# A change to a kernel

A Trainium2 kernel in Tile. Each change is traced through the code before it is run; then its result is given, and at the end why.

## The inputs

From the reference program:

~~~python
D_MODEL = 2048
BATCH = 1
SEQ = 256
DEPTH = 1
PLE_DIM = 256
D_FF = 5632
DIFF_HEADS = 8
DIFF_HEAD_DIM = 64
DIFF_V_DIM = 2 * DIFF_HEAD_DIM
DIFF_WIDTH = DIFF_HEADS * 2 * DIFF_HEAD_DIM
HGRN_HEADS = 8
HGRN_K = 128
HGRN_V = 128
HGRN_WIDTH = HGRN_HEADS * HGRN_K
HGRN_CHUNK = 64
Q_BLOCK = 128
REL_BUCKETS = 32
REL_MAX_DIST = 128
N_IN = 3 * DIFF_WIDTH + 4 * HGRN_WIDTH + 2 * D_MODEL
EPS = 1e-6
kernel_name = "hybrid_diffattn_hgrn2_macaron_block"
_drawn_inputs = setup_inputs
def setup_inputs(seed: int = 0) -> dict:
    key = jax.random.key(seed)
    ks = jax.random.split(key, 32)
    def nrm(k, shape, scale):
        return jax.random.normal(k, shape, jnp.float32) * scale
    def gain(k, shape):
        return 1.0 + 0.1 * jax.random.normal(k, shape, jnp.float32)
    L = DEPTH
    return {
        'x': nrm(ks[0], (BATCH, SEQ, D_MODEL), 1.0),
        'p': nrm(ks[1], (L, BATCH, SEQ, PLE_DIM), 1.0),
        'ffn1_norm': gain(ks[2], (L, D_MODEL)),
        'ffn1_w_gate': nrm(ks[3], (L, D_MODEL, D_FF), D_MODEL ** -0.5),
        'ffn1_w_up': nrm(ks[4], (L, D_MODEL, D_FF), D_MODEL ** -0.5),
        'ffn1_w_down': nrm(ks[5], (L, D_FF, D_MODEL), D_FF ** -0.5),
        'mix_norm': gain(ks[6], (L, D_MODEL)),
        'w_in': nrm(ks[7], (L, D_MODEL, N_IN), D_MODEL ** -0.5),
        'q_norm': gain(ks[8], (L, DIFF_HEAD_DIM)),
        'k_norm': gain(ks[9], (L, DIFF_HEAD_DIM)),
        'lambda_q1': nrm(ks[10], (L, DIFF_HEAD_DIM), 0.1),
        'lambda_k1': nrm(ks[11], (L, DIFF_HEAD_DIM), 0.1),
        'lambda_q2': nrm(ks[12], (L, DIFF_HEAD_DIM), 0.1),
        'lambda_k2': nrm(ks[13], (L, DIFF_HEAD_DIM), 0.1),
        'diff_subln': gain(ks[14], (L, DIFF_V_DIM)),
        'rel_bias': nrm(ks[15], (REL_BUCKETS, DIFF_HEADS), 0.5),
        'hgrn_lb_logits': nrm(ks[16], (L + 1, HGRN_WIDTH), 0.5),
        'hgrn_norm': gain(ks[17], (L, HGRN_V)),
        'w_branch_a': nrm(ks[18], (L, DIFF_WIDTH, D_MODEL), DIFF_WIDTH ** -0.5),
        'w_branch_b': nrm(ks[19], (L, HGRN_WIDTH, D_MODEL), HGRN_WIDTH ** -0.5),
        'w_out': nrm(ks[20], (L, D_MODEL, D_MODEL), D_MODEL ** -0.5),
        'ffn2_norm': gain(ks[21], (L, D_MODEL)),
        'ffn2_w_gate': nrm(ks[22], (L, D_MODEL, D_FF), D_MODEL ** -0.5),
        'ffn2_w_up': nrm(ks[23], (L, D_MODEL, D_FF), D_MODEL ** -0.5),
        'ffn2_w_down': nrm(ks[24], (L, D_FF, D_MODEL), D_FF ** -0.5),
        'ple_gate_norm': gain(ks[25], (L, D_MODEL)),
        'w_ple_gate': nrm(ks[26], (L, D_MODEL, D_MODEL), D_MODEL ** -0.5),
        'w_ple_proj': nrm(ks[27], (L, PLE_DIM, D_MODEL), PLE_DIM ** -0.5),
        'ple_post_norm': gain(ks[28], (L, D_MODEL)),
    }
def setup_inputs(seed=0):
    import zlib
    import numpy as np
    out = dict(_drawn_inputs(seed))
    spreads = {}
    factors = {'lambda_q1': 200.0,
     'hgrn_lb_logits': 3.654,
     'ple_gate_norm': 3.434,
     'lambda_q2': 60.696,
     'lambda_k2': 26.336}
    for name, (base, spread) in spreads.items():
        noise = np.random.default_rng([zlib.crc32(name.encode()), seed]).standard_normal(out[name].shape)
        drawn = base * np.exp(spread * noise) if base else spread * noise
        out[name] = __import__('jax').numpy.asarray(drawn.astype(out[name].dtype))
    for name, factor in factors.items():
        out[name] = (out[name] * factor).astype(out[name].dtype)
    return out
~~~

## The kernel

This version passes the check below. Parts that the changes do not touch are left out, as marked.

~~~python
import math
from contextlib import ExitStack
import numpy as np
import concourse.bass as bass
import concourse.tile as tile
from concourse import mybir
from concourse._compat import with_exitstack
F32 = mybir.dt.float32
F32R = mybir.dt.float32r
BF16 = mybir.dt.bfloat16
I32 = mybir.dt.int32
AF = mybir.ActivationFunctionType
ALU = mybir.AluOpType
AX = mybir.AxisListType
PSUM = bass.MemoryType.PSUM
DRAM = bass.MemoryType.DRAM
P = 128
SEQ = 256
NT = SEQ // P
D = 2048
KD = D // P
DFF = 5632
NH = 8
HD = 64
VD = 128
PLE = 256
NB = 512
HALF = NB // 2
EPS = 1e-6
BUCKETS = 32
MAX_DIST = 128
NEG = -1e30
LAMBDA_INIT = 0.8 - 0.6 * math.exp(-0.3 * 0)
TOEP = 384
LEVELS = [1, 2, 4, 8, 16, 32, 64]
G_FFN1, G_MIX, G_FFN2, G_PLE = range(4)
S_Q, S_K, S_SUB, S_HG = range(4)
AHEAD = 3
WARM = 10
BANK = {"P2": "C11", "P1": "C12", "P7": "C22", "P6": "C12", "P5": "C12", "P4": "C21", "P3": "C12"}
SEVEN_LATE = ["P7", "P1", "P6", "P5", "P2", "P4", "P3"]
LEADS = {0: 5, 2: 3, 4: 2}
APART = {**BANK, "P1": "U", "P6": "U", "P5": "U"}
SEVEN = ["P2", "P1", "P7", "P6", "P5", "P4", "P3"]
KS = 4
FPARTS = [(0, 6), (6, 14), (14, 22)]
@with_exitstack
def block_kernel(ctx: ExitStack, tc: tile.TileContext, a: dict, out: bass.AP):
    nc = tc.nc
    ctx.enter_context(tc.manual_schedule())
    base = ctx.enter_context(tc.tile_pool(name="base", bufs=1))
    wp = ctx.enter_context(tc.tile_pool(name="wp", bufs=4))
    psA = ctx.enter_context(tc.tile_pool(name="psA", bufs=4, space=PSUM))
    psT = ctx.enter_context(tc.tile_pool(name="psT", bufs=2, space=PSUM))
    psM = ctx.enter_context(tc.tile_pool(name="psM", bufs=2, space=PSUM))
    dr = ctx.enter_context(tc.tile_pool(name="dr", bufs=1, space=DRAM))
    uid = [0]
    def T(pool, shape, tag, dt=F32, **kw):
        uid[0] += 1
        return pool.tile(shape, dt, tag=tag, name=f"{tag}_{uid[0]}", **kw)
    def tcol(tt):
        return slice(tt * P, (tt + 1) * P)
    def ccol(c):
        return slice(c * NB, (c + 1) * NB)
    plan = []
    def add(w, chunks, groups):
        plan.extend((w, c, g) for c in chunks for g in range(groups))
    KG, HG = KD // 2, NH // 2
    MIX = ["q0", "k0", "v0", "q1", "k1", "v1", "i0", "i1", "a0", "f0", "o0", "f1", "o1", "g0", "g1", "a1", "a2", "a3"]
    FIRST = {"q": 0, "k": 2, "v": 4, "o": 6, "f": 8, "i": 10, "g": 12, "a": 14, "b": 18}
    def add_pair(w, c, g0, g1, lead=None):
        seven = [(w, c, f"{p}@{g0}") for p in (SEVEN if lead is None else SEVEN_LATE)]
        plain = [(w, cc, g) for cc in (c, c + 1) for g in range(g0 + KS // 2, g1)]
        order = plain[: lead or 0]
        for p, g in zip(seven, plain[lead or 0 :]):
            order += [p, g]
        plan.extend(order + plain[(lead or 0) + len(seven) :])
    def add_ffn(gu, down):
        for c0, c1 in FPARTS:
            for c in range(c0, c1, 2):
                add_pair(gu, c, 0, KG, LEADS.get(c))
            for c in range(0, D // NB, 2):
                add_pair(down, c, c0, c1, None if c1 - c0 > len(SEVEN) else 0)
    add_ffn("gu1", "down1")
    for m in MIX:
        add("w_in", [FIRST[m[0]] + int(m[1])], KG)
    add("w_a", range(4), HG)
    for c in range(4):
        add("w_in", [FIRST["b"] + c], KG)
        add("w_b", [c], HG)
    add("w_out", range(4), KG)
    add_ffn("gu2", "down2")
    for c in (0, 1):
        add("w_pg", [c], KG)
        add("w_pp", [2 * c, 2 * c + 1], 1)
    add("w_pg", [2, 3], KG)
    at = [0]
    ready = {}
    before_prep = {}
    fpool = [None]
    sraw = {}
    PLACE = {"B11": (0, 0), "B12": (1, 0), "B21": (0, 1), "B22": (1, 1)}
    def load_four(w, c, g0, names):
        r = sraw.setdefault((w, c, g0), {"done": set()})
        for name in names:
            r[name] = T(fpool[0], [P, 2, NB], "four", bufs=4)
            nc.sync.dma_start(r[name], a[w][c + PLACE[name][0], g0 + PLACE[name][1]])
    def is_seven(g):
        return isinstance(g, str)
    def prep_seven(n):
        w, c, g = plan[n]
        p, g0 = g.split("@")
        r = sraw[w, c, int(g0)]
        def halve(src):
            sh = T(fpool[0], [P, 2, NB], "sh", F32R, bufs=2)
            sl = T(fpool[0], [P, 2, NB], "sl", F32R, bufs=2)
            split(sh, sl, src)
            ready[n] = (sh, sl)
        def minus(dst, x, y):
            nc.vector.tensor_tensor(dst, x, y, op=ALU.subtract)
        if "T3" not in r:
            r["T3"] = T(fpool[0], [P, 2, NB], "sum")
            minus(r["T3"], r["B22"], r["B12"])
        if p == "P2":
            halve(r["B21"])
        elif p == "P1":
            halve(r["B11"])
            minus(r["B12"], r["B12"], r["B11"])
        elif p == "P7":
            halve(r["T3"])
        elif p == "P6":
            halve(r["T2"])
        elif p == "P5":
            halve(r["B12"])
            minus(r["T2"], r["B21"], r["T2"])
        elif p == "P4":
            halve(r["T2"])
        else:
            halve(r["B22"])
        r["done"].add(p)
        if "T2" not in r and {"P1", "P7"} <= r["done"]:
            r["T2"] = T(fpool[0], [P, 2, NB], "sum")
            minus(r["T2"], r["B22"], r["B12"])
    def prep(n):
        if n >= len(plan):
            return
        if n in before_prep:
            for do in before_prep[n]:
                do()
        w, c, g = plan[n]
        if is_seven(g):
            prep_seven(n)
            return
        raw = T(wp, [P, 2, NB], "raw", bufs=5)
        wh = T(wp, [P, 2, NB], "wh", F32R)
        wl = T(wp, [P, 2, NB], "wl", F32R)
        parts = [slice(0, 1), slice(1, 2)] if n == 0 else [slice(0, 2)]
        for ks in parts:
            nc.sync.dma_start(raw[:, ks, :], a[w][c, g][:, ks, :])
        for ks in parts:
            nc.scalar.copy(wh[:, ks, :], raw[:, ks, :])
            nc.vector.tensor_tensor(wl[:, ks, :], raw[:, ks, :], wh[:, ks, :].bitcast(F32), op=ALU.subtract)
        ready[n] = (wh, wl)
    tasks = []
    owed = [False]
    def spawn(task):
        alive = next(task, "end") != "end"
        if owed[0]:
            advance()
        if alive:
            tasks.append(task)
    def advance():
        owed[0] = False
        for t in list(tasks):
            if next(t, "end") == "end":
                tasks.remove(t)
    def drain():
        while tasks:
            advance()
    WHOLE = slice(0, NB)
    def three(dst, hi, lo, wh, wl, first, last, again=False):
        nc.tensor.matmul(dst, hi, wh, start=first, stop=False, skip_group_check=again)
        nc.tensor.matmul(dst, hi, wl, start=False, stop=False, skip_group_check=again)
        nc.tensor.matmul(dst, lo, wh, start=False, stop=last, skip_group_check=again)
    def group(n, act, first, last, dsts):
        AH, AL, k0 = act[:3]
        wh, wl = ready[n]
        for k2 in range(2):
            kt = 2 * plan[n][2] + k2
            for dst, tt, cols in dsts:
                hi, lo = AH[:, kt - k0, tcol(tt)], AL[:, kt - k0, tcol(tt)]
                three(dst, hi, lo, wh[:, k2, cols], wl[:, k2, cols], first and k2 == 0, last and k2 == 1)
    def begin(item):
        n = at[0]
        assert plan[n] == item, (plan[n], item)
        if owed[0]:
            advance()
        prep(n + AHEAD)
        at[0] += 1
        owed[0] = True
        return n
    def stream(w, c, groups, act, dsts, held=0, g0=0):
        for g in range(g0, g0 + groups - held):
            n = begin((w, c, g))
            group(n, act, g == g0, g == g0 + groups - 1, dsts)
            if g < g0 + groups - 1:
                advance()
    def pair(w, c, act, count, copies, done, bank_of):
        banks, opened, left = {}, set(), {}
        home = {"U": (psM, "ms")}
        AH, AL, k0, ZH, ZL = act
        def banks_of(item):
            _, cc, g = item
            if is_seven(g):
                return [bank_of[g[:2]]]
            return ["C11", "C21"] if cc == c else ["C12", "C22"]
        items = plan[at[0] : at[0] + count]
        for item in items:
            for b in banks_of(item):
                left[b] = left.get(b, 0) + 1
        for item in items:
            n = begin(item)
            _, cc, g = item
            wh, wl = ready[n]
            for tt, b in enumerate(banks_of(item)):
                if b not in banks:
                    pool, tag = home.get(b, (psA, "acc"))
                    banks[b] = T(pool, [P, NB], tag)
                left[b] -= 1
            names = banks_of(item)
            last = {b: left[b] == 0 or is_seven(g) and g[:2] in copies for b in names}
            for k2 in range(2):
                for tt, b in enumerate(names):
                    if is_seven(g):
                        z = int(g[1]) - 1
                        hi, lo = ZH[:, z, k2, :], ZL[:, z, k2, :]
                    else:
                        hi, lo = (t[:, 2 * g + k2 - k0, tcol(tt)] for t in (AH, AL))
                    three(
                        banks[b], hi, lo, wh[:, k2, :], wl[:, k2, :],
                        b not in opened, last[b] and k2 == 1, b in ("C12", "C22", "U"),
                    )
                    opened.add(b)
            if is_seven(g) and g[:2] in copies:
                copies[g[:2]](banks[names[0]])
            for both in (("C11", "C21"), ("C12", "C22")):
                if any(b in names for b in both) and all(left[b] == 0 for b in both):
                    spawn(done[both](*[banks[b] for b in both]))
                    break
            else:
                advance()
    def product(w, c, groups, act, g0=0):
        acc = [T(psA, [P, NB], "acc") for _ in range(NT)]
        stream(w, c, groups, act, [(acc[tt], tt, WHOLE) for tt in range(NT)], g0=g0)
        return acc
    def last_product(w, c, groups, act):
        dsts = [(T(psA, [P, NB], "acc"), 0, WHOLE)]
        for cols in (slice(0, HALF), slice(HALF, NB)):
            dsts.append((T(psM, [P, NB], "ms")[:, :HALF], 1, cols))
        stream(w, c, groups, act, dsts, AHEAD)
        for d in dsts:
            for i in range(AHEAD):
                group(at[0] + i, act, False, i == AHEAD - 1, [d])
            yield d
    def split(H, L, src, gain=None):
        if gain is None:
            nc.scalar.copy(H, src)
            nc.vector.tensor_tensor(L, src, H.bitcast(F32), op=ALU.subtract)
        else:
            nc.scalar.activation(H, src, AF.Copy, scale=gain)
            nc.vector.scalar_tensor_tensor(L, src, gain, H.bitcast(F32), op0=ALU.mult, op1=ALU.subtract)
    def inv_rms(ss, n, count, tag):
        m = T(base, [P, n], tag + "m", bufs=2)
        nc.vector.tensor_scalar(m, ss, 1.0 / count, EPS, op0=ALU.mult, op1=ALU.add)
        r = T(base, [P, n], tag + "r", bufs=4)
        nc.gpsimd.tensor_tensor(r, m, neghalf[:, :n], op=ALU.pow)
        return r
    def row_rms(ss4):
        ss = T(base, [P, NT], "ss", bufs=2)
        nc.vector.tensor_reduce(ss, ss4, axis=AX.X, op=ALU.add)
        return inv_rms(ss, NT, D, "row")
    def square_sum(dst, src):
        junk = T(base, [P, NB], "junk", bufs=2)
        nc.scalar.activation(junk, src, AF.Square, accum_out=dst)
    def two_k_tiles(src_of, H, L, kt, gain=None):
        tp = T(psT, [P, 2, SEQ], "tp")
        for i in range(2):
            for tt in range(NT):
                nc.tensor.transpose(tp[:, i, tcol(tt)], src_of(tt, kt + i), ident)
        if gain is None:
            split(H[:, kt : kt + 2, :], L[:, kt : kt + 2, :], tp)
        else:
            for i in range(2):
                split(H[:, kt + i, :], L[:, kt + i, :], tp[:, i, :], gain[:, kt + i : kt + i + 1])
    def transposes(src, n=4, order=None):
        tp = T(psT, [P, 4, P], "tp")
        for i in range(n):
            nc.tensor.transpose(tp[:, i, :], src[:, i * P : (i + 1) * P], ident if order is None else order)
        return tp
    def new_act(seven=False):
        Z = len(SEVEN) * 2 * P
        flat = [T(base, [P, Z + (KD - KS) * SEQ], n, F32R) for n in ("AH", "AL")]
        if not seven:
            return (*[f[:, : KD * SEQ].rearrange("p (k n) -> p k n", n=SEQ) for f in flat], 0)
        rest = [f[:, Z:].rearrange("p (k n) -> p k n", n=SEQ) for f in flat]
        return (*rest, KS, *[f[:, :Z].rearrange("p (z k n) -> p z k n", k=2, n=P) for f in flat])
    def seven_inputs(act, lo, hi, only=None):
        A = {"A11": lo[:, :, tcol(0)], "A21": lo[:, :, tcol(1)], "A12": hi[:, :, tcol(0)], "A22": hi[:, :, tcol(1)]}
        def operand(p, src):
            split(act[3][:, int(p[1]) - 1], act[4][:, int(p[1]) - 1], src)
        def combined(p, name, x, y, op):
            A[name] = T(base, [P, 2, P], "comb", bufs=2)
            nc.vector.tensor_tensor(A[name], A[x], A[y], op=op)
            operand(p, A[name])
        combined("P7", "S3", "A11", "A21", ALU.subtract)
        operand("P1", A["A11"])
        yield
        combined("P5", "S1", "A21", "A22", ALU.add)
        combined("P6", "S2", "S1", "A11", ALU.subtract)
        yield
        operand("P2", A["A12"])
        combined("P3", "S4", "A12", "S2", ALU.subtract)
        operand("P4", A["A22"])
    def scaled_pair(src, gain):
        dst = T(base, [P, 2, SEQ], "xs", bufs=2)
        for i in range(2):
            nc.scalar.activation(dst[:, i, :], src[:, i, :], AF.Copy, scale=gain[:, i : i + 1])
        return dst
    def new_ss4():
        return T(base, [P, NT, 4], "ss4", bufs=2)
    def add_to_x(acc, c, scale, more):
        for tt in range(NT):
            for src in (acc[tt], more[tt]):
                if src is not None:
                    nc.vector.scalar_tensor_tensor(
                        x[:, tt, ccol(c)], src, scale, x[:, tt, ccol(c)], op0=ALU.mult, op1=ALU.add
                    )
    def residual(acc, c, scale, ss4, act, gain, done=None, more=(None, None)):
        add_to_x(acc, c, scale, more)
        for tt in range(NT):
            square_sum(ss4[:, tt, c : c + 1], x[:, tt, ccol(c)])
        yield
        if c == 0 and act[2]:
            both = []
            for k in (0, 2):
                tp = T(psT, [P, 2, SEQ], "tp")
                for i in range(2):
                    for tt in range(NT):
                        nc.tensor.transpose(tp[:, i, tcol(tt)], x[:, tt, (k + i) * P : (k + i + 1) * P], ident)
                both.append(scaled_pair(tp, gain[:, k : k + 2]))
                yield
            yield from seven_inputs(act, *both)
            return
        for k in (0, 2):
            two_k_tiles(
                lambda tt, i: x[:, tt, (i + act[2]) * P : (i + act[2] + 1) * P],
                act[0], act[1], 4 * c + k - act[2], gain[:, act[2] :],
            )
            if k == 0:
                yield
        if done is not None:
            done(row_rms(ss4))
    def residual_part(acc, c, scale, more):
        add_to_x(acc, c, scale, more)
        yield
    rs = [None]
    def set_rs(r):
        rs[0] = r
    def ffn(gu, down, act, gain_next):
        with tc.tile_pool(name=gu, bufs=1) as fp:
            fpool[0] = fp
            asked = set()
            for n in range(at[0], len(plan)):
                w, c, g = plan[n]
                if w not in (gu, down) or not is_seven(g):
                    continue
                p, g0 = g.split("@")
                if (w, c, g0) in asked:
                    continue
                asked.add((w, c, g0))
                names = ["B22", "B12", "B11", "B21"] if p == "P7" else ["B21", "B22", "B12", "B11"]
                when = [n - 3] * 4 if w == down or c else [n - 2, n - 1, n + 1, n + 2]
                for m, name in zip(when, names):
                    before_prep.setdefault(m, []).append(
                        lambda w=w, c=c, g0=int(g0), name=name: load_four(w, c, g0, [name])
                    )
            nact = ss4 = None
            Z = len(SEVEN) * 2 * P
            for part, (c0, c1) in enumerate(FPARTS):
                flat = [T(fp, [P, Z + (2 * (FPARTS[-1][1] - FPARTS[-1][0]) - KS) * SEQ], n, F32R) for n in ("hH", "hL")]
                hH, hL = (f[:, Z:].rearrange("p (k n) -> p k n", n=SEQ) for f in flat)
                hact = (hH, hL, 2 * c0 + KS, *[f[:, :Z].rearrange("p (z k n) -> p z k n", k=2, n=P) for f in flat])
                def copies():
                    keep = {}
                    def copy(name):
                        def run(acc):
                            keep[name] = T(fp, [P, NB], name, bufs=2 if name in ("p1", "p7") else 1)
                            nc.scalar.copy(keep[name], acc)
                            if name == "u2":
                                nc.vector.tensor_tensor(keep["p7"], keep["p7"], keep["u2"], op=ALU.add)
                        return run
                    return keep, {"P1": copy("p1"), "P7": copy("p7"), "P6": copy("u2"), "P5": copy("u4")}
                def gated(gate, up, tt, s, h):
                    nc.scalar.activation(s, gate, AF.Silu, scale=rs[0][:, tt : tt + 1])
                    nc.vector.scalar_tensor_tensor(h, up, rs[0][:, tt : tt + 1], s, op0=ALU.mult, op1=ALU.mult)
                first_two = []
                def turn(h, k):
                    if k >= KS:
                        two_k_tiles(lambda tt, kt: h[tt][:, (kt - k + KS) * P : (kt - k + KS + 1) * P], hH, hL, k - KS)
                        return
                    tp = T(psT, [P, 2, SEQ], "tp")
                    for i in range(2):
                        for tt in range(NT):
                            nc.tensor.transpose(tp[:, i, tcol(tt)], h[tt][:, i * P : (i + 1) * P], ident)
                    first_two.append(T(base, [P, 2, SEQ], "xs", bufs=2))
                    nc.scalar.copy(first_two[-1], tp)
                    if k:
                        yield
                        yield from seven_inputs(hact, *first_two)
                def one(c):
                    keep, at_copies = copies()
                    def plus(name, acc):
                        nc.vector.tensor_tensor(keep[name], acc, keep[name], op=ALU.add)
                        return keep[name]
                    def left_chunk(c11, c21):
                        o = [plus("p1", c11), plus("p7", c21)]
                        yield
                        while rs[0] is None:
                            yield
                        for tt in range(NT):
                            gated(o[tt][:, :HALF], o[tt][:, HALF:], tt, o[tt][:, :HALF], o[tt][:, HALF:])
                        yield
                        yield
                        yield from turn([t[:, HALF:] for t in o], 2 * (c - c0))
                    def right_chunk(c12, c22):
                        e = T(fp, [P, NB], "e")
                        if c == 0:
                            nc.vector.tensor_tensor(e, c12, keep["u4"], op=ALU.add)
                            c12 = e
                        elif rs[0] is None:
                            nc.scalar.copy(e, c12)
                            c12 = e
                        else:
                            gated(c12[:, :HALF], c12[:, HALF:], 0, e[:, :HALF], e[:, HALF:])
                        o = plus("u4", c22)
                        yield
                        while rs[0] is None:
                            yield
                        if c12 is e:
                            gated(e[:, :HALF], e[:, HALF:], 0, e[:, :HALF], e[:, HALF:])
                        gated(o[:, :HALF], o[:, HALF:], 1, o[:, :HALF], o[:, HALF:])
                        yield
                        yield
                        yield from turn([e[:, HALF:], o[:, HALF:]], 2 * (c - c0) + 2)
                    pair(
                        gu, c, act, len(SEVEN) + 2 * KG - KS, at_copies,
                        {("C11", "C21"): left_chunk, ("C12", "C22"): right_chunk},
                        APART if c == 0 else BANK,
                    )
                for c in range(c0, c1, 2):
                    one(c)
                final = part == len(FPARTS) - 1
                if final:
                    nact = new_act(False)
                    ss4 = new_ss4()
                def two(c):
                    keep, at_copies = copies()
                    def update(c, acc, more):
                        if final:
                            done = set_rs if c == 3 else None
                            return residual(acc, c, 0.5, ss4, nact, gain_next, done, more)
                        return residual_part(acc, c, 0.5, more)
                    pair(
                        down, c, hact, len(SEVEN) + 2 * (c1 - c0) - KS, at_copies,
                        {
                            ("C11", "C21"): lambda *acc: update(c, acc, (keep["p1"], keep["p7"])),
                            ("C12", "C22"): lambda *acc: update(c + 1, acc, (None, keep["u4"])),
                        },
                        BANK,
                    )
                for c in range(0, D // NB, 2):
                    two(c)
        return nact
    gains = T(base, [P, 4, KD], "gains")
    nc.sync.dma_start(gains, a["gains"])
    neghalf = T(base, [P, 16], "neghalf")
    nc.vector.memset(neghalf, -0.5)
    warm = T(base, [P, NB], "warm", BF16)
    nc.vector.memset(warm, 0.0)
    spin = T(psM, [P, NB], "ms")
    for _ in range(WARM):
        nc.tensor.matmul(spin, warm[:, :P], warm, start=True, stop=True)
    nc.scalar.activation(T(base, [P, 1], "one"), neghalf[:, 0:1], AF.Silu)
    smalls = T(base, [P, 5], "small")
    small, gsub = smalls[:, 0:4], smalls[:, 4:5]
    ident = T(base, [P, P], "ident")
    x = T(base, [P, NT, D], "x")
    ss4 = new_ss4()
    act = new_act(True)
    def load_xT(g):
        xT = T(base, [P, 2, SEQ], "junk", bufs=2)
        nc.sync.dma_start(xT, a["xT"][:, 2 * g : 2 * g + 2, :])
        for i in range(2):
            kt = 2 * g + i
            split(act[0][:, kt - KS, :], act[1][:, kt - KS, :], xT[:, i, :], gains[:, G_FFN1, kt : kt + 1])
    def load_seven():
        both = []
        yield
        for g in range(2):
            xT = T(base, [P, 2, SEQ], "xs", bufs=2)
            nc.sync.dma_start(xT, a["xT"][:, 2 * g : 2 * g + 2, :])
            both.append(xT)
            yield
        for g in range(2):
            for i in range(2):
                kt = 2 * g + i
                nc.scalar.activation(
                    both[g][:, i, :], both[g][:, i, :], AF.Copy, scale=gains[:, G_FFN1, kt : kt + 1]
                )
        yield from seven_inputs(act, *both)
    def load_x(tt, c):
        nc.sync.dma_start(x[:, tt, ccol(c)], a["x"][tcol(tt), ccol(c)])
    for g in range(KS // 2, KG):
        before_prep[plan.index(("gu1", 0, g))] = [lambda g=g: load_xT(g)]
    for g in range(KG):
        before_prep.setdefault(KG + 1 + g, []).append(lambda g=g: load_x(*divmod(g, 4)))
    for n in range(AHEAD):
        prep(n)
    nc.scalar.dma_start(ident, a["ident"])
    nc.scalar.dma_start(small, a["small"])
    def first_sums():
        for _ in range(KG + 3):
            yield
        for tt in range(NT):
            for c in range(4):
                square_sum(ss4[:, tt, c : c + 1], x[:, tt, ccol(c)])
                yield
        r = row_rms(ss4)
        yield
        yield
        set_rs(r)
    spawn(load_seven())
    spawn(first_sums())
    act = ffn("gu1", "down1", act, gains[:, G_MIX])
    mid = ctx.enter_context(ExitStack())
    mp = mid.enter_context(tc.tile_pool(name="mid", bufs=1))
    GA = T(mp, [P, NT, D], "GA")
    V = T(mp, [P, NT, NH * VD], "V")
# ... lines 549 to 551 left out
    def mix(m):
        return product("w_in", FIRST[m[0]] + int(m[1]), KG, act)
    def rcol(tt):
        return rs[0][:, tt : tt + 1]
    def spread(r, groups, width):
        return r.rearrange("p (g o) -> p g o", o=1).to_broadcast([P, groups, width])
    def copy_scaled(acc, dst, c):
        for tt in range(NT):
            nc.scalar.activation(dst[:, tt, ccol(c)], acc[tt], AF.Copy, scale=rcol(tt))
        yield
    def gate(acc, dst, c):
        for tt in range(NT):
            nc.scalar.activation(dst[:, tt, ccol(c)], acc[tt], AF.Sigmoid, scale=rcol(tt))
        yield
    def branch_input(y, H, L, gain):
        for k in range(0, NH, 2):
            tp = T(psT, [P, 2, SEQ], "tp")
            for i in range(2):
                for tt in range(NT):
                    nc.tensor.transpose(tp[:, i, tcol(tt)], y[:, tt, (k + i) * P : (k + i + 1) * P], ident)
            split(H[:, k : k + 2, :], L[:, k : k + 2, :], tp, gain)
            yield
    with tc.tile_pool(name="att", bufs=1) as ap:
# ... lines 575 to 580 left out
        def make_bias():
# ... lines 582 to 590 left out
            yield
            pv = T(psM, [P, NB], "ms")
            nc.tensor.matmul(pv[:NH, :TOEP], relb, hot, start=True, stop=True)
            vec = T(ap, [NH, TOEP], "hot")
            nc.scalar.copy(vec, pv[:NH, :TOEP])
            toep = dr.tile([NH, TOEP], F32, tag="toep", name="toep")
            nc.gpsimd.dma_start(toep, vec)
# ... lines 598 to 604 left out
            nc.vector.scalar_tensor_tensor(
                neglam, lexp[:, 1:2], -LAMBDA_INIT, lexp[:, 0:1], op0=ALU.add, op1=ALU.subtract
            )
            have.add("bias")
        have = set()
        def normed(acc, dst, c, gain, key):
            rr = []
            for tt in range(NT):
                sq = T(ap, [P, 8, HD], "tok", bufs=3)
                nc.scalar.activation(sq, acc[tt].rearrange("p (g d) -> p g d", d=HD), AF.Square, scale=rcol(tt))
                ss = T(ap, [P, 8], "qks", bufs=2)
                nc.vector.tensor_reduce(ss, sq, axis=AX.X, op=ALU.add)
                rr.append(inv_rms(ss, 8, HD, "qk"))
            yield
            yield
# ... lines 620 to 627 left out
            for tt in range(NT):
                tp = transposes(t[tt].rearrange("p g d -> p (g d)"), order=flip if dst is qT else None)
                nc.scalar.activation(dst[:, 4 * c : 4 * c + 4, tcol(tt)], tp, AF.Copy, scale=gain)
                yield
            have.add(key)
        PARTS = ((0, slice(0, SEQ), slice(0, SEQ)), (1, slice(SEQ, 3 * P), slice(P, SEQ)))
        def head(h, ya):
# ... lines 635 to 638 left out
            for j in range(2):
                hs = slice(j * HD, (j + 1) * HD)
                sp = T(psM, [P, NB], "ms")
                nc.tensor.matmul(sp[:, 0:SEQ], qT[hs, h, P:SEQ], kT[hs, h, :], start=True, stop=True)
                nc.tensor.matmul(sp[:, SEQ : SEQ + P], qT[hs, h, 0:P], kT[hs, h, 0:P], start=True, stop=True)
                sps.append(sp)
            yield
            for j in range(2):
# ... lines 647 to 670 left out
            aT = T(ap, [P, 3, P], "aT", bufs=2)
            nc.scalar.copy(aT, tp[:, 0:3, :])
            yield
            while f"v{h // 4}" not in have:
                yield
            op = T(psT, [P, 4, P], "tp")
# ... lines 677 to 679 left out
            nc.tensor.matmul(op[:, 1, :], aT[:, 1, :], dv[:, 1, vs], start=False, stop=True)
            nc.scalar.copy(ya[:, :, vs], op[:, 0:2, :])
        def attention():
            ya = T(ap, [P, NT, NH * VD], "ya")
            for h in range(NH):
                while not {f"q{h // 4}", f"k{h // 4}", "bias"} <= have:
                    yield
                spawn(head(h, ya))
# ... lines 688 to 704 left out
            yield
            yield from branch_input(ya, yaH, yaL, gsub)
        spawn(make_bias())
        for m in MIX[:9]:
            acc = mix(m)
            c = int(m[1])
            if m[0] in "qk":
                which = "qk".index(m[0])
                spawn(normed(acc, (qT, kT)[which], c, small[:, S_Q + which : S_Q + which + 1], m))
            elif m[0] == "v":
                spawn(copy_scaled(acc, dv, c))
                have.add(m)
                if c == 0:
                    spawn(attention())
            elif m[0] == "i":
                spawn(copy_scaled(acc, V, c))
            else:
                spawn(gate(acc, GA, c))
        acc_f0 = mix("f0")
        drain()
    sgp = mid.enter_context(tc.tile_pool(name="sgp", bufs=1))
    SG = T(sgp, [P, NT, NH * VD], "SG")
    with tc.tile_pool(name="hg", bufs=1) as hp:
        masks = T(hp, [P, len(LEVELS), 64], "masks", I32)
        nc.gpsimd.dma_start(masks, a["masks"])
        lb2 = T(hp, [P, 2, NH], "lb2")
# ... lines 731 to 734 left out
        def lower_bound():
            yield
            nc.vector.tensor_tensor(lmax, lb2[:, 0, :], lb2[:, 1, :], op=ALU.max)
            for r in range(2):
                nc.vector.tensor_tensor(lb2[:, r, :], lb2[:, r, :], lmax, op=ALU.subtract)
            nc.scalar.activation(lb2, lb2, AF.Exp)
            nc.vector.tensor_tensor(lmax, lb2[:, 0, :], lb2[:, 1, :], op=ALU.add)
            nc.vector.reciprocal(lmax, lmax)
            nc.vector.tensor_tensor(lb, lb2[:, 0, :], lmax, op=ALU.mult)
            nc.vector.tensor_scalar(omlb, lb, -1.0, 1.0, op0=ALU.mult, op1=ALU.add)
        def silu(acc, tt, dst):
            nc.scalar.activation(dst, acc[tt], AF.Sigmoid, scale=rcol(tt))
            nc.vector.scalar_tensor_tensor(dst, acc[tt], rcol(tt), dst, op0=ALU.mult, op1=ALU.mult)
# ... lines 748 to 761 left out
        def query(acc, g, q, then):
            t = [T(hp, [P, NB], "tok", bufs=2) for _ in range(NT)]
            for tt in range(NT):
                silu(acc, tt, t[tt])
            yield
            for tt in range(NT):
                nc.scalar.copy(q[:, :, tt, :], transposes(t[tt]))
                yield
            yield from then
        def silu_og(acc, c):
            for tt in range(NT):
                silu(acc, tt, SG[:, tt, ccol(c)])
            yield
        def halves(t, m):
            return t.rearrange("p h t (b u m) -> p (h t b) u m", u=2, m=m)
        def scores(f, k, q, A, off):
# ... lines 778 to 785 left out
            S = T(hp, [P, 4, NT, P], "S")
# ... lines 787 to 844 left out
        def recurrence(g, f, k, q):
            A = T(hp, [P, 4, NT, P], "A", bufs=2)
            off = T(hp, [P, 4, P], "off", bufs=2)
            yield from scores(f, k, q, A, off)
            scored[g] = (A, off)
            busy[0] = False
        scored = {}
        busy = [False]
        def start_recurrence(g, f, k, q):
            while busy[0]:
                yield
            busy[0] = True
            yield from recurrence(g, f, k, q)
# ... lines 858 to 873 left out
        def finish():
            for g in range(2):
                while g not in scored:
                    yield
                yield from outputs(*scored[g], g)
        spawn(finish())
        def branch_a(acc, c):
            for tt in range(NT):
                nc.vector.tensor_tensor(GA[:, tt, ccol(c)], GA[:, tt, ccol(c)], acc[tt], op=ALU.mult)
            yield
# ... lines 884 to 887 left out
    with tc.tile_pool(name="mrg", bufs=1) as gp:
# ... lines 889 to 893 left out
        def gate_b(acc):
            for tt in range(NT):
                nc.scalar.activation(gb[tt], acc[tt], AF.Sigmoid, scale=rcol(tt))
            yield
        def branch_b(acc, c):
            for tt in range(NT):
                nc.vector.tensor_tensor(gb[tt], gb[tt], acc[tt], op=ALU.mult)
                nc.vector.tensor_tensor(GA[:, tt, ccol(c)], GA[:, tt, ccol(c)], gb[tt], op=ALU.add)
            yield
            for k in (0, 2):
                two_k_tiles(lambda tt, kt: GA[:, tt, kt * P : (kt + 1) * P], mH, mL, 4 * c + k)
                if k == 0:
                    yield
# ... lines 907 to 918 left out
    with tc.tile_pool(name="ple", bufs=1) as pp:
# ... lines 920 to 927 left out
        def split_p():
            yield
            split(*pact[:2], pT)
        def embed(acc, c):
            for tt in range(NT):
                square_sum(pss[:, tt, c : c + 1], acc[tt])
                nc.vector.tensor_tensor(pg[:, tt, ccol(c)], acc[tt], gpost[:, ccol(c)], op=ALU.mult)
            if c == 3:
                r = row_rms(pss)
                yield
                yield
                for tt in range(NT):
                    nc.vector.tensor_scalar(pg[:, tt, :], pg[:, tt, :], r[:, tt : tt + 1], None, op0=ALU.mult)
                pr[0] = r
            yield
        def finish_chunk(dsts, c, queue):
            o = []
            for acc, tt, cols in dsts:
                o.append(T(pp, [P, NB], "o", bufs=4)[:, : cols.stop - cols.start])
                nc.scalar.activation(o[-1], acc, AF.Sigmoid, scale=rcol(tt))
            while pr[0] is None:
                yield
            for t, (_, tt, cols) in zip(o, dsts):
                xs = slice(c * NB + cols.start, c * NB + cols.stop)
                nc.vector.tensor_tensor(t, t, pg[:, tt, xs], op=ALU.mult)
                nc.vector.tensor_tensor(t, t, x[:, tt, xs], op=ALU.add)
                queue.dma_start(out[tcol(tt), xs], t)
        def gate_chunk(c):
            acc = product("w_pg", c, KG, act)
            spawn(finish_chunk([(acc[tt], tt, WHOLE) for tt in range(NT)], c, nc.gpsimd))
# ... lines 958 to 966 left out
def _blocks(w):
    k, n = w.shape
    return np.ascontiguousarray(w.reshape(k // (2 * P), 2, P, n // NB, NB).transpose(3, 0, 2, 1, 4))
def _gate_up(gate, up):
    k, n = gate.shape
    both = np.stack([gate.reshape(k, n // HALF, HALF), up.reshape(k, n // HALF, HALF)], axis=2)
    return _blocks(both.reshape(k, 2 * n))
def _feature_major(w):
    n, m = w.shape
    return np.ascontiguousarray(w.reshape(n // P, P, m).transpose(1, 0, 2))
def _buckets(dist):
    n = np.maximum(dist, 0)
    exact = BUCKETS // 2
    nf = np.maximum(n, 1).astype(np.float32)
    large = exact + (
        np.log(nf / np.float32(exact)) / np.float32(math.log(MAX_DIST / exact)) * np.float32(BUCKETS - exact)
    ).astype(np.int32)
    return np.where(n < exact, n, np.minimum(large, BUCKETS - 1))
def _constants():
    j = np.arange(TOEP)
    dist = SEQ - 1 - j
    hot = np.zeros((BUCKETS + 1, TOEP), np.float32)
    ok = dist >= 0
    hot[_buckets(dist)[ok], j[ok]] = 1.0
    hot[BUCKETS, ~ok] = NEG
    s = np.arange(P)[:, None]
    t = np.arange(64)[None, :]
    masks = np.stack([(s // (2 * m) == t // m) & (s % (2 * m) < m) for m in LEVELS], axis=1).astype(np.int32)
    return hot, masks
def _layout(v):
# ... lines 997 to 1001 left out
    small = np.stack(
        [np.tile(v["q_norm"][0], 2), np.tile(v["k_norm"][0], 2), v["diff_subln"][0], v["hgrn_norm"][0]], axis=1
# ... lines 1004 to 1029 left out
def build(arrays):
    import concourse.bacc as bacc
    nc = bacc.Bacc("TRN2", target_bir_lowering=False, num_devices=1, dynamic_dma_scratch_size=4096)
    aps = {
        n: nc.dram_tensor(f"in_{n}", w.shape, mybir.dt.from_np(w.dtype), kind="ExternalInput").ap()
        for n, w in arrays.items()
    }
    out = nc.dram_tensor("out_y", (SEQ, D), F32, kind="ExternalOutput").ap()
    with tile.TileContext(nc) as tc:
        block_kernel(tc, aps, out)
    return nc
def kernel(**inputs):
    from concourse.bass_utils import run_bass_kernel_spmd
    arrays = _layout(inputs)
    nc = build(arrays)
    r = run_bass_kernel_spmd(nc, [{f"in_{n}": w for n, w in arrays.items()}], core_ids=[0])
    return r.results[0]["out_y"].reshape(1, SEQ, D)
~~~

## The check

Each version is built for the chip and then run in the instruction-level simulator with its race detector on. The run must end, and the outputs must be finite and agree with the reference within bounds. A version can fail by a data race, a semaphore race, a deadlock, NaN or inf, wrong values, a read of memory that it has not written, or a refusal by the build. The simulator fills memory that was never written with NaN and refuses most reads of bytes that still belong to an earlier tile. Tile gives a tile its slot at its first write; tiles of one tag take their slots in the order in which the code first writes them, while other ready work may be reordered; a deadlock over slots is found when the kernel is built. The race detector takes semaphore waits and drains, with what follows from them, as order. Queue order serves between TensorE's matmuls and transposes, except in the row-tile case below; on another engine it does not order a compute instruction's write after an earlier compute instruction's read, whatever the distance. It also counts as data races, when nothing orders them, two engines on one PSUM bank and 32-partition quadrant, reads included; two matmuls from different row tiles of one tiling mode into one bank and quadrant; and two Pool instructions in which different Q7 cores both read or both write the same 16 partitions, the cores being counted from each operand's start partition. A wait on an engine's compute instruction covers its earlier compute instructions. Most reads of SBUF or PSUM bytes last written under another tensor's name are refused, padding included.

## Change 1, to the kernel above

~~~diff
--- before.py
+++ after.py
@@ -39,11 +39,13 @@
 WARM = 10
 BANK = {"P2": "C11", "P1": "C12", "P7": "C22", "P6": "C12", "P5": "C12", "P4": "C21", "P3": "C12"}
 SEVEN_LATE = ["P7", "P1", "P6", "P5", "P2", "P4", "P3"]
-LEADS = {0: 5, 2: 3, 4: 2}
+SEVEN_PAIRS = ["P7", "P1", "P2", "P6", "P4", "P5", "P3"]
+LEADS = {"gu": {0: 9, 2: 6, 4: 5, 6: 4, 8: 1}, "down": {0: 3, 2: 2}}
 APART = {**BANK, "P1": "U", "P6": "U", "P5": "U"}
+ALL_APART = {**APART, "P7": "V"}
 SEVEN = ["P2", "P1", "P7", "P6", "P5", "P4", "P3"]
 KS = 4
-FPARTS = [(0, 6), (6, 14), (14, 22)]
+FPARTS = [(0, 8), (8, 14), (14, 22)]
 @with_exitstack
 def block_kernel(ctx: ExitStack, tc: tile.TileContext, a: dict, out: bass.AP):
     nc = tc.nc
@@ -69,18 +71,24 @@
     MIX = ["q0", "k0", "v0", "q1", "k1", "v1", "i0", "i1", "a0", "f0", "o0", "f1", "o1", "g0", "g1", "a1", "a2", "a3"]
     FIRST = {"q": 0, "k": 2, "v": 4, "o": 6, "f": 8, "i": 10, "g": 12, "a": 14, "b": 18}
     def add_pair(w, c, g0, g1, lead=None):
-        seven = [(w, c, f"{p}@{g0}") for p in (SEVEN if lead is None else SEVEN_LATE)]
+        kinds = SEVEN if lead is None else SEVEN_LATE if lead < len(SEVEN) else SEVEN_PAIRS
+        seven = [(w, c, f"{p}@{g0}") for p in kinds]
         plain = [(w, cc, g) for cc in (c, c + 1) for g in range(g0 + KS // 2, g1)]
-        order = plain[: lead or 0]
-        for p, g in zip(seven, plain[lead or 0 :]):
-            order += [p, g]
-        plan.extend(order + plain[(lead or 0) + len(seven) :])
+        lead = lead or 0
+        if lead >= len(SEVEN):
+            plain.sort(key=lambda item: item[2])
+        order, rest = plain[:lead], plain[lead:]
+        for i, p in enumerate(seven):
+            order.append(p)
+            if rest and (len(rest) >= len(seven) - i - 1 or i % 2):
+                order.append(rest.pop(0))
+        plan.extend(order + rest)
     def add_ffn(gu, down):
         for c0, c1 in FPARTS:
             for c in range(c0, c1, 2):
-                add_pair(gu, c, 0, KG, LEADS.get(c))
+                add_pair(gu, c, 0, KG, LEADS["gu"].get(c))
             for c in range(0, D // NB, 2):
-                add_pair(down, c, c0, c1, None if c1 - c0 > len(SEVEN) else 0)
+                add_pair(down, c, c0, c1, None if c0 else LEADS["down"][c])
     add_ffn("gu1", "down1")
     for m in MIX:
         add("w_in", [FIRST[m[0]] + int(m[1])], KG)
@@ -112,8 +120,8 @@
         p, g0 = g.split("@")
         r = sraw[w, c, int(g0)]
         def halve(src):
-            sh = T(fpool[0], [P, 2, NB], "sh", F32R, bufs=2)
-            sl = T(fpool[0], [P, 2, NB], "sl", F32R, bufs=2)
+            sh = T(fpool[0], [P, 2, NB], "sh", F32R, bufs=3)
+            sl = T(fpool[0], [P, 2, NB], "sl", F32R, bufs=3)
             split(sh, sl, src)
             ready[n] = (sh, sl)
         def minus(dst, x, y):
@@ -132,11 +140,14 @@
             halve(r["T2"])
         elif p == "P5":
             halve(r["B12"])
-            minus(r["T2"], r["B21"], r["T2"])
         elif p == "P4":
+            if "P5" not in r["done"]:
+                minus(r["T2"], r["B21"], r["T2"])
             halve(r["T2"])
         else:
             halve(r["B22"])
+        if p == "P5" and "P4" not in r["done"]:
+            minus(r["T2"], r["B21"], r["T2"])
         r["done"].add(p)
         if "T2" not in r and {"P1", "P7"} <= r["done"]:
             r["T2"] = T(fpool[0], [P, 2, NB], "sum")
@@ -207,7 +218,7 @@
                 advance()
     def pair(w, c, act, count, copies, done, bank_of):
         banks, opened, left = {}, set(), {}
-        home = {"U": (psM, "ms")}
+        home = {"U": (psM, "ms"), "V": (psM, "ms")}
         AH, AL, k0, ZH, ZL = act
         def banks_of(item):
             _, cc, g = item
@@ -321,6 +332,36 @@
         operand("P2", A["A12"])
         combined("P3", "S4", "A12", "S2", ALU.subtract)
         operand("P4", A["A22"])
+    def seven_inputs_spread(act, lo, hi):
+        A11, A21, A12, A22 = lo[:, :, tcol(0)], lo[:, :, tcol(1)], hi[:, :, tcol(0)], hi[:, :, tcol(1)]
+        S3, S2 = (T(base, [P, 2, P], "comb", bufs=2) for _ in range(2))
+        def high(p, src):
+            nc.scalar.copy(act[3][:, p - 1], src)
+        def low(p, src):
+            nc.vector.tensor_tensor(act[4][:, p - 1], src, act[3][:, p - 1].bitcast(F32), op=ALU.subtract)
+        nc.vector.tensor_tensor(S3, A11, A21, op=ALU.subtract)
+        nc.vector.tensor_tensor(A21, A21, A22, op=ALU.add)
+        nc.vector.tensor_tensor(S2, A21, A11, op=ALU.subtract)
+        yield
+        high(7, S3)
+        high(1, A11)
+        yield
+        low(7, S3)
+        low(1, A11)
+        high(5, A21)
+        high(6, S2)
+        yield
+        low(5, A21)
+        low(6, S2)
+        nc.vector.tensor_tensor(A21, A12, S2, op=ALU.subtract)
+        high(2, A12)
+        high(4, A22)
+        yield
+        high(3, A21)
+        low(2, A12)
+        low(4, A22)
+        yield
+        low(3, A21)
     def scaled_pair(src, gain):
         dst = T(base, [P, 2, SEQ], "xs", bufs=2)
         for i in range(2):
@@ -335,11 +376,15 @@
                     nc.vector.scalar_tensor_tensor(
                         x[:, tt, ccol(c)], src, scale, x[:, tt, ccol(c)], op0=ALU.mult, op1=ALU.add
                     )
+            if tt == 0 and any(m is not None for m in more):
+                yield
     def residual(acc, c, scale, ss4, act, gain, done=None, more=(None, None)):
-        add_to_x(acc, c, scale, more)
+        yield from add_to_x(acc, c, scale, more)
         for tt in range(NT):
             square_sum(ss4[:, tt, c : c + 1], x[:, tt, ccol(c)])
         yield
+        if any(m is not None for m in more):
+            yield
         if c == 0 and act[2]:
             both = []
             for k in (0, 2):
@@ -361,7 +406,7 @@
         if done is not None:
             done(row_rms(ss4))
     def residual_part(acc, c, scale, more):
-        add_to_x(acc, c, scale, more)
+        yield from add_to_x(acc, c, scale, more)
         yield
     rs = [None]
     def set_rs(r):
@@ -379,7 +424,7 @@
                     continue
                 asked.add((w, c, g0))
                 names = ["B22", "B12", "B11", "B21"] if p == "P7" else ["B21", "B22", "B12", "B11"]
-                when = [n - 3] * 4 if w == down or c else [n - 2, n - 1, n + 1, n + 2]
+                when = [n - 3] * 4 if w == down or c else [n - 3, n - 2, n - 1, n + 1]
                 for m, name in zip(when, names):
                     before_prep.setdefault(m, []).append(
                         lambda w=w, c=c, g0=int(g0), name=name: load_four(w, c, g0, [name])
@@ -394,7 +439,8 @@
                     keep = {}
                     def copy(name):
                         def run(acc):
-                            keep[name] = T(fp, [P, NB], name, bufs=2 if name in ("p1", "p7") else 1)
+                            keep[name] = T(fp, [P, NB], name, bufs=1 if name == "u2" else 2)
+                            keep["of_" + name] = acc
                             nc.scalar.copy(keep[name], acc)
                             if name == "u2":
                                 nc.vector.tensor_tensor(keep["p7"], keep["p7"], keep["u2"], op=ALU.add)
@@ -416,9 +462,11 @@
                     nc.scalar.copy(first_two[-1], tp)
                     if k:
                         yield
-                        yield from seven_inputs(hact, *first_two)
+                        yield from seven_inputs_spread(hact, *first_two)
                 def one(c):
                     keep, at_copies = copies()
+                    lead = LEADS["gu"].get(c, 0)
+                    bank_of = ALL_APART if lead >= len(SEVEN) else APART if lead > 3 else BANK
                     def plus(name, acc):
                         nc.vector.tensor_tensor(keep[name], acc, keep[name], op=ALU.add)
                         return keep[name]
@@ -434,14 +482,13 @@
                         yield from turn([t[:, HALF:] for t in o], 2 * (c - c0))
                     def right_chunk(c12, c22):
                         e = T(fp, [P, NB], "e")
-                        if c == 0:
+                        if bank_of is not BANK:
                             nc.vector.tensor_tensor(e, c12, keep["u4"], op=ALU.add)
-                            c12 = e
-                        elif rs[0] is None:
-                            nc.scalar.copy(e, c12)
                             c12 = e
                         else:
                             gated(c12[:, :HALF], c12[:, HALF:], 0, e[:, :HALF], e[:, HALF:])
+                        if bank_of is ALL_APART:
+                            plus("u4", keep["of_p7"])
                         o = plus("u4", c22)
                         yield
                         while rs[0] is None:
@@ -455,7 +502,7 @@
                     pair(
                         gu, c, act, len(SEVEN) + 2 * KG - KS, at_copies,
                         {("C11", "C21"): left_chunk, ("C12", "C22"): right_chunk},
-                        APART if c == 0 else BANK,
+                        bank_of,
                     )
                 for c in range(c0, c1, 2):
                     one(c)
@@ -505,7 +552,8 @@
             split(act[0][:, kt - KS, :], act[1][:, kt - KS, :], xT[:, i, :], gains[:, G_FFN1, kt : kt + 1])
     def load_seven():
         both = []
-        yield
+        for _ in range(4):
+            yield
         for g in range(2):
             xT = T(base, [P, 2, SEQ], "xs", bufs=2)
             nc.sync.dma_start(xT, a["xT"][:, 2 * g : 2 * g + 2, :])
@@ -523,13 +571,13 @@
     for g in range(KS // 2, KG):
         before_prep[plan.index(("gu1", 0, g))] = [lambda g=g: load_xT(g)]
     for g in range(KG):
-        before_prep.setdefault(KG + 1 + g, []).append(lambda g=g: load_x(*divmod(g, 4)))
+        before_prep.setdefault(KG + 4 + g, []).append(lambda g=g: load_x(*divmod(g, 4)))
     for n in range(AHEAD):
         prep(n)
     nc.scalar.dma_start(ident, a["ident"])
     nc.scalar.dma_start(small, a["small"])
     def first_sums():
-        for _ in range(KG + 3):
+        for _ in range(KG + 6):
             yield
         for tt in range(NT):
             for c in range(4):
~~~

### Trace

1. The diff in order.
 - Constants: `SEVEN_PAIRS`, `LEADS` per weight, `ALL_APART` (P7 to bank "V"), `FPARTS` (0,8),(8,14),(14,22).
 - `add_pair`/`add_ffn`: new interleaving of the plan.
 - `prep_seven`: `sh`/`sl` bufs 2 to 3, and the T2 rewrite moves between P5 and P4.
 - `home`: "V" from psM.
 - `seven_inputs_spread`: new, on xs and comb tiles.
 - `add_to_x` becomes a generator that yields between tt=0 and tt=1; `residual` and `residual_part` use `yield from`.
 - `when` offsets for c=0; `u4` bufs 2; `keep["of_p7"]`.
 - `right_chunk`: new sums, and the `rs[0] is None` copy is gone.
 - Delays of `load_seven`, `load_x` and `first_sums`.

2. Plan for gu c=0: 12 plain items, lead 9, sorted by g.
 - Positions: 0-8 plain, P7 9, P1 10, plain 11, P2 12, P6 13, plain 14, P4 15, P5 16, plain 17, P3 18.
 - `load_xT` falls at 0, 2, 4, 6, 8 and 14, each before the first group using it.
 - The four loads fall at prep 6, 7, 8, 10 (B22, B12, B11, B21). P7 needs B22/B12, P1 needs B11, and P2 at 12 needs B21. All are written before they are read.

3. Is T2 right in SEVEN_PAIRS?
 - P1 makes T2 = B22-B12' and P6 halves it. P4 finds P5 not done, so it rewrites T2 = B21-T2 and halves it.
 - P5 then finds P4 done and skips the rewrite. In SEVEN_LATE, P5 does the rewrite and P4 skips it. Each order rewrites once.

4. "four" has 4 slots and the loads come at n-3.
 - Previous P3 against n-3: 18/22, 37/40, 55/58, 73/76, 91/94, 109/112, 127/130.
 - Down (8,14) c=2: start 186, n-3=183, and P3 of the earlier pair is 183. The fourth load waits on the old B22, whose readers are emitted just after it.
 - Those readers are a ScalarE copy and a VectorE subtract. The load sits on the sync queue, and nothing ahead of the readers needs it. No cycle.

5. Bank arithmetic.
 - `ALL_APART`: U holds P1+P6+P5 and V holds P7. `e = c12 + u4` comes first, then `plus("u4", keep["of_p7"])`, then `+ c22`. That is U4+P3 and U4+P7.
 - In APART, P7 opens C22 before any plain c+1 item (lead 6: P7, then pl6), so the p7 copy is pure.
 - In BANK with lead 1, 2 or 3, P5 is copied before the first c+1 plain item.
 - U and V fill the two `ms` slots. V's last read is in the step run at the spawn at item 18, before the next U at item 27.

6. Could `rs[0]` be None in the BANK branch? In ffn1 `set_rs` runs after item 23, and the first BANK gu pair is c=8 at item 114. `first_sums` reads x chunk j after item 13+j; the load is emitted at item 9+j.

7. `seven_inputs_spread`.
 - S3 reads A21 before it becomes S1, S2 reads S1, and S4 overwrites A21 only after `low(5, A21)`.
 - Each `high` precedes its `low`. comb holds exactly S3 and S2.
 - Part 0's down needs the operands at item 79; they are ready near item 35. For g=7 in down, the turn comes after item 78 and the use is at 84.

8. Space in the ffn.
 - base, bytes: gains 256, neghalf 64, warm 1024, one and small 64, ident 512, x 16384, ss4 64, AH/AL 38912, junk 4096, xs 4096, comb 2048, and about 900 of small tags: 68,420.
 - wp: 20480+16384+16384 = 53,248.
 - fp: four 16384, sum 4096, sh/sl 24576, hH/hL 38912, p1/p7 8192, u2 2048, u4 4096, e 2048: 100,352.
 - Total 222,020. The Trainium skill's SBUF page gives 224 KiB active, less the DMA scratch. With `dynamic_dma_scratch_size=4096` that is 225,280, so it fits by about 3 KiB. Base tags in omitted lines are not counted.

9. `add_to_x` with a yield: who reads `more`, and when? For chunk c+1, `more` is `(None, keep["u4"])`, and `u4` is a tile of `fp`.
 - In the old code both tt iterations ran inside the first `next(task)` of `spawn`, thus inside `with tc.tile_pool(name=gu, bufs=1) as fp`.
 - Now `if tt == 0 and any(m is not None for m in more): yield` stops after tt=0. The tt=1 read of `keep["u4"]` comes at the next `advance`.

10. The last down pair (14,22), c=2: 19 items, the last a plain c+1 item, so C12/C22 complete there.
 - `spawn` calls `next(task)` (the tt=0 part), then `advance()` for the other tasks because `owed[0]` is True, and only then appends this task.
 - `two(2)` returns, the loop ends, and `fp` closes. `ffn` has no `drain()`, unlike the attention block, which drains inside its `with`.
 - The next `advance` follows the first w_in group, after pools `mid` and `att` open and `make_bias` has run to its first yield. Only there is `scalar_tensor_tensor(x[:, 1, ...], keep["u4"], ...)` written. The u4 read is thus certainly emitted after its pool closed; the same happens after gu2.

11. What follows from a read past the pool's exit?
 - `att` and `mid` take over space that `fp` gave up: 121,668 + 100,352 bytes leave no room for them beside it. Their first writes must wait for fp's tiles to be released, and a release depends on every accessor, the late u4 read included.
 - That read is a VectorE instruction emitted behind the first writes of `att` (`make_bias` up to its first yield) under `manual_schedule`. If one of those sits before it on VectorE, or before something it waits for, each waits on the other.
 - If the release instead ignores late accessors, the read meets a released tile. `make_bias` and the lines allocating `att` are partly left out, so which instruction closes the cycle is not visible.

12. Other deferred reads: chunk 2's `p7` read comes one item after its spawn at item 11, inside the pool. The acc banks live in psA and persist. In the earlier parts the next items run inside `fp`.

13. Weighing: plan, sums, banks and slots hold, and space is tight but fits. The one fault is the u4 read deferred beyond fp's life. It arises on every schedule, first between down1 and w_in. The likeliest form is a slot or pool deadlock found at build; a refused read of released bytes comes second. A pass remains possible if the builder releases late and orders the read ahead of the new pools' writes.

Verdict before the run: it deadlocks (chance of passing: 27 in 100).

### Result

The version deadlocked.

~~~text
DeadlockException: Deadlock detected!
Tile raw_1221_6031 (needed by I-6034, InstDMACopy from kernel.py::170) is waiting for a slot of tag 'raw' of pool 'wp' (bufs=5); all of that tag's slots are held by raw_1194_5897, raw_1199_5921, raw_1207_5953, raw_1211_5980, raw_1218_6013.
If the tiles on a line above must be live at the same time, raise bufs= for their tag or give some of them another tag.
  line 1092, in kernel: nc = build(arrays)
  line 1086, in build: with tile.TileContext(nc) as tc:
~~~

## Trying a fix

Steps 10 and 11 found it. `raw_1221` (kernel.py::170) lacks one of five slots; by tile count, `raw_1194` to `raw_1218` are the first `w_in` blocks after `ffn`, likely stuck behind a pool-opening write. The leftover `u4` read must be emitted before `fp` closes, in both ffns.

~~~diff
--- before.py
+++ after.py
@@ -528,4 +528,5 @@
                 for c in range(0, D // NB, 2):
                     two(c)
+            advance()
         return nact
     gains = T(base, [P, 4, KD], "gains")
~~~

The last `spawn` leaves chunk 3 at the yield after tt=0. One `advance()` inside the `with` emits the tt=1 sum and the square sums, so no later step reads `fp`; chunk 2 has finished by then. No tile is added. The remaining `residual` steps move one advance earlier, still before `w_in` group 6 reads their k-tiles. Wrong values, races or faults in ffn2, hidden by the early stop, remain the risk. Chance of passing: 80 in 100.

The patched version passed the check.

The run bears out the cause, and the one call covers both uses of `ffn`; it was not run on a chip. The patch cures the fault for the check. It puts only the last chunk's tt=1 half and its square sums back inside the pool, with that task's later steps one advance earlier; the yields stay in the code. Two readings rest partly on left-out lines, the count that places the tiles in `w_in` and the blocking write; the run did not test them. With `AHEAD = 3` the first three `w_in` blocks are prepared inside `ffn`, so the count gives the held tiles as the first ones prepared after it, from the fourth block on.

## Why change 1 failed

A tile's release depends on all its accessors, and new tiles in that space wait for the release, so a task that reads a pool's tile has to emit that read before the pool's `with` ends, or at least not behind work that waits for the release. Under `manual_schedule` the late read can queue behind work waiting for it. Before the change `add_to_x` had no yield, so both halves were written in the first `next(task)`, inside `fp`.

On a chip. The build stops while the instructions are being ordered, so no program exists and nothing reaches a chip.

On a chip. The build stops while the instructions are being ordered, so no program exists and nothing reaches a chip.

The trace in hindsight. Steps 9 and 10 decided it, and they hold: "The tt=1 read of `keep["u4"]` comes at the next `advance`", after `fp` has closed. Step 11 left open which instruction closes the cycle, since it may lie in left-out lines; the message shows the deadlock as exhaustion of `raw`. The alternative, a refused read of released bytes, was not what came first. The patched version keeps the change's space, slots and T2 order, and it passed, so no second fault was hidden there for this check.

To carry over. When a yield is added inside a task that reads tiles of a scoped pool, find every task still unfinished when the pool closes, and check that all its accesses to that pool's tiles are written before the `with` ends, by a drain or enough advances inside it if need be.
